# A change to a kernel

A Trainium2 kernel in Tile. Each change is traced through the code before it is run; then its result is given, and at the end why.

## The inputs

From the reference program:

~~~python
D_MODEL = 2048
BATCH = 1
SEQ = 256
DEPTH = 1
EPS = 1e-6
A_HEADS = 16
A_KV_HEADS = 4
A_HEAD_DIM = 64
A_WIDTH = A_HEADS * A_HEAD_DIM
A_KV_WIDTH = A_KV_HEADS * A_HEAD_DIM
WINDOW = 128
BLOCK = 128
ROT_DIM = A_HEAD_DIM // 4
ROPE_THETA = 500000.0
B_HEADS = 8
B_KEY_DIM = 128
B_VAL_DIM = 128
B_KEY_WIDTH = B_HEADS * B_KEY_DIM
B_WIDTH = B_HEADS * B_VAL_DIM
CHUNK = 64
FF_DIM = 5632
PLE_DIM = 256
SPLITS = (A_WIDTH, A_KV_WIDTH, A_KV_WIDTH, B_KEY_WIDTH, B_KEY_WIDTH, B_WIDTH, B_WIDTH, D_MODEL, D_MODEL)
IN_DIM = A_WIDTH + 2 * A_KV_WIDTH + 2 * B_KEY_WIDTH + 2 * B_WIDTH + 2 * D_MODEL
kernel_name = "hybrid_swa_sink_hgrn2_macaron_ple"
_drawn_inputs = setup_inputs
def setup_inputs(seed: int = 0) -> dict:
    key = jax.random.key(seed)
    ks = jax.random.split(key, 24)
    def nrm(k, shape, fan_in):
        return jax.random.normal(k, shape, jnp.float32) * fan_in ** -0.5
    def gain(k, shape):
        return 1.0 + 0.02 * jax.random.normal(k, shape, jnp.float32)
    return {
        "x": jax.random.normal(ks[0], (BATCH, SEQ, D_MODEL), jnp.float32),
        "p": jax.random.normal(ks[1], (DEPTH, BATCH, SEQ, PLE_DIM), jnp.float32),
        "positions": jnp.broadcast_to(jnp.arange(SEQ, dtype=jnp.int32), (BATCH, SEQ)),
        "ffn1_norm": gain(ks[2], (DEPTH, D_MODEL)),
        "ffn1_w_gate": nrm(ks[3], (DEPTH, D_MODEL, FF_DIM), D_MODEL),
        "ffn1_w_up": nrm(ks[4], (DEPTH, D_MODEL, FF_DIM), D_MODEL),
        "ffn1_w_down": nrm(ks[5], (DEPTH, FF_DIM, D_MODEL), FF_DIM),
        "mix_norm": gain(ks[6], (DEPTH, D_MODEL)),
        "w_in": nrm(ks[7], (DEPTH, D_MODEL, IN_DIM), D_MODEL),
        "attn_sinks": 0.5 * jax.random.normal(ks[8], (DEPTH, A_HEADS), jnp.float32),
        "hgrn_lower_bound": 0.1 * jax.random.normal(ks[9], (DEPTH + 1, B_KEY_WIDTH), jnp.float32),
        "hgrn_norm": gain(ks[10], (DEPTH, B_WIDTH)),
        "w_up_a": nrm(ks[11], (DEPTH, A_WIDTH, D_MODEL), A_WIDTH),
        "w_up_b": nrm(ks[12], (DEPTH, B_WIDTH, D_MODEL), B_WIDTH),
        "w_out": nrm(ks[13], (DEPTH, D_MODEL, D_MODEL), D_MODEL),
        "ffn2_norm": gain(ks[14], (DEPTH, D_MODEL)),
        "ffn2_w_gate": nrm(ks[15], (DEPTH, D_MODEL, FF_DIM), D_MODEL),
        "ffn2_w_up": nrm(ks[16], (DEPTH, D_MODEL, FF_DIM), D_MODEL),
        "ffn2_w_down": nrm(ks[17], (DEPTH, FF_DIM, D_MODEL), FF_DIM),
        "ple_norm": gain(ks[18], (DEPTH, D_MODEL)),
        "ple_w_gate": nrm(ks[19], (DEPTH, D_MODEL, D_MODEL), D_MODEL),
        "ple_w_proj": nrm(ks[20], (DEPTH, PLE_DIM, D_MODEL), PLE_DIM),
        "final_norm": gain(ks[21], (D_MODEL,)),
    }
def setup_inputs(seed=0):
    import zlib
    import numpy as np
    out = dict(_drawn_inputs(seed))
    spreads = {}
    factors = {'ffn1_norm': 6.663,
     'mix_norm': 6.206,
     'attn_sinks': 200.0,
     'hgrn_lower_bound': 8.0,
     'hgrn_norm': 24.31,
     'ffn2_norm': 25.191,
     'ple_norm': 200.0,
     'final_norm': 21.088,
     'p': 3.05,
     'ple_w_gate': 13.026,
     'ple_w_proj': 3.04}
    for name, (base, spread) in spreads.items():
        noise = np.random.default_rng([zlib.crc32(name.encode()), seed]).standard_normal(out[name].shape)
        drawn = base * np.exp(spread * noise) if base else spread * noise
        out[name] = __import__('jax').numpy.asarray(drawn.astype(out[name].dtype))
    for name, factor in factors.items():
        out[name] = (out[name] * factor).astype(out[name].dtype)
    return out
~~~

## The kernel

This version passes the check below. Parts that the changes do not touch are left out, as marked.

~~~python
import math
from contextlib import ExitStack
import numpy as np
import concourse.bass as bass
import concourse.tile as tile
from concourse import mybir
from concourse._compat import with_exitstack
F32 = mybir.dt.float32
F32R = mybir.dt.float32r
I32 = mybir.dt.int32
U8 = mybir.dt.uint8
AF = mybir.ActivationFunctionType
ALU = mybir.AluOpType
AX = mybir.AxisListType
P = 128
D = 2048
S = 256
KC = D // P
FF = 5632
# ... lines 20 to 25 stand in the diff
        self.tc, self.nc, self.pool = tc, tc.nc, pool
        self.order, self.aps = order, aps
        self.done = 0
        self.used = 0
        self.ready = {}
        self.delayed = []
        self.queues = [[], []]
    def later(self, n, fn):
        self.delayed.append([n, fn])
    def pump(self):
# ... lines 36 to 39 left out
        for _, fn in due:
            fn()
# ... lines 42 to 47 left out
    def drain(self):
        while self.delayed or any(self.queues):
            self.pump()
    def prep(self, parts=1):
# ... lines 52 to 56 left out
        src = self.aps[name]
        for j in idx:
            src = src[j]
        with self.tc.high_priority(offset=prio):
            raw = self.pool.tile([P, 1024], F32, tag="raw", name=f"raw{i}", bufs=6)
            hi = self.pool.tile([P, 1024], F32R, tag="whi", name=f"whi{i}", bufs=5)
            lo = self.pool.tile([P, 1024], F32R, tag="wlo", name=f"wlo{i}", bufs=5)
            n = 1024 // parts
            for p in range(parts):
                c = slice(p * n, (p + 1) * n)
                nc.sync.dma_start(raw[:, c], src[:, c])
                nc.scalar.copy(hi[:, c], raw[:, c])
                nc.vector.tensor_tensor(lo[:, c], raw[:, c], hi[:, c].bitcast(F32), op=ALU.subtract)
        self.ready[i] = (hi, lo)
    def next(self, key):
        i = self.used
        assert self.order[i] == key, (self.order[i], key)
        self.used += 1
        while self.done < min(i + 1 + AHEAD, len(self.order)):
# ... lines 76 to 87 stand in the diff
        order.append((name, tuple(idx)))
    def block(name, nb, kg1=8, kg0=0):
# ... lines 90 to 108 stand in the diff
            for h in (2 * j, 2 * j + 1):
                for w in ("w_f", "w_q"):
                    for hh in range(2):
# ... lines 112 to 127 stand in the diff
        block("ple_gate", nb)
    return order
@with_exitstack
def decoder_layer(ctx: ExitStack, tc: tile.TileContext, io, out):
    nc = tc.nc
    const = ctx.enter_context(tc.tile_pool(name="const", bufs=1))
    sb = ctx.enter_context(tc.tile_pool(name="sb", bufs=1))
    psum = ctx.enter_context(tc.tile_pool(name="psum", bufs=1, space=bass.MemoryType.PSUM))
    def acc(name):
        return psum.tile([P, 512], F32, tag="acc", name=name, bufs=4)
    def misc(shape, name):
        return psum.tile(shape, F32, tag="misc", name=name, bufs=4)
    counter = [0]
# ... lines 141 to 149 stand in the diff
    ident = const.tile([P, P], F32, name="ident")
    vecs = const.tile([P, 72], F32, name="vecs")
    ones = const.tile([P, P], F32, name="ones")
    nhalf = const.tile([P, 4], F32, name="nhalf")
    nc.gpsimd.memset(nhalf, -0.5)
    nc.gpsimd.memset(ones, 1.0)
    warm = const.tile([P, 4], F32, name="warm")
    nc.scalar.activation(warm, nhalf, AF.Silu)
# ... lines 158 to 165 stand in the diff
    def split_scaled(dst, src, g, vector=False):
        if vector:
            nc.vector.tensor_scalar(dst[:, 0], src, g, None, op0=ALU.mult)
        else:
            nc.scalar.activation(dst[:, 0], src, AF.Copy, scale=g)
        nc.vector.scalar_tensor_tensor(dst[:, 1], src, g, dst[:, 0].bitcast(F32), op0=ALU.mult, op1=ALU.subtract)
# ... lines 172 to 196 stand in the diff
    def broadcast_cols(r, stage):
        dg = gtile([P, 2, P], name="dg")
        ps = misc([P, S], uid("rb"))
        for t in range(2):
            nc.vector.tensor_scalar(dg[:, t], ident, r[:, t:t + 1], None, op0=ALU.mult)
            nc.tensor.matmul(ps[:, t * P:(t + 1) * P], ones, dg[:, t], start=True, stop=True)
        rB = sb.tile([P, S], F32, tag="rB", name=f"rB{stage}", bufs=1)
        nc.scalar.copy(rB, ps)
        return rB
    def block_a(name, nb, stat, kgs=8, kg0=0, bank=acc):
        ps = [bank(uid("pa")) for _ in range(2)]
        for j in range(kgs):
            parts = [v.rearrange("p (c n) -> p c n", c=2) for v in W.next((name, (kg0 + j, nb)))]
            mm_a(ps, parts, stat, j, (0, 1), j == kgs - 1)
        return ps
    def mm_a(ps, parts, stat, j, ts, last, cols=slice(0, 512)):
        hi, lo = (v[:, :, cols] for v in parts)
        for c in range(2):
            ks = stat(2 * j + c)
            for t in ts:
                tok = slice(t * P, (t + 1) * P)
                nc.tensor.matmul(ps[t], ks[:, 0, tok], hi[:, c], start=(j == 0 and c == 0), stop=False)
                nc.tensor.matmul(ps[t], ks[:, 1, tok], hi[:, c], start=False, stop=False)
        for c in range(2):
            ks = stat(2 * j + c)
# ... lines 222 to 237 stand in the diff
            hi, lo = W.next((name, (f, j)))
            hi, lo = (v.rearrange("p (c n) -> p c n", c=8) for v in (hi, lo))
            for c0 in (0, 4):
                k = 8 * j + c0
                mm_b(ps, hi[:, c0:c0 + 4], lo[:, c0:c0 + 4], lambda c: mov(k + c), k == 0, k + 4 == 8 * halves)
        return ps
    def mm_b(ps, hi, lo, mov, first, last):
        for c in range(4 - last):
            nc.tensor.matmul(ps, hi[:, c], mov(c), start=(first and c == 0), stop=False)
        for c in range(4):
            nc.tensor.matmul(ps[:, 0:S], lo[:, c], mov(c)[:, 0], start=False, stop=False)
        if last:
            nc.tensor.matmul(ps, hi[:, 3], mov(3), start=False, stop=True)
    def evac_b(dst, ps, rB=None):
        nc.scalar.copy(dst, ps[:, S:2 * S])
        nc.vector.tensor_tensor(dst, ps[:, 0:S], dst, op=ALU.add)
        if rB is not None:
            nc.vector.tensor_tensor(dst, dst, rB, op=ALU.mult)
# ... lines 256 to 331 stand in the diff
    sink = const.tile([P, 16], F32, name="sink")
    neg = const.tile([P, 1], F32, name="neg")
    hlb = const.tile([P, 8, 2], F32, name="hlb")
    pos = const.tile([P, 2], I32, name="pos")
    freq = const.tile([P, 8], F32, name="freq")
    lb = const.tile([P, 8], F32, name="lb")
    omlb = const.tile([P, 8], F32, name="omlb")
    cs = const.tile([P, 2, 2, 16], F32, name="cs")
    def mix_constants():
        for t_, n_ in ((cpT, "cpT"), (sink, "sink"), (hlb, "hlb"), (pos, "pos"), (freq, "freq")):
            load_in_order(t_, io[n_])
        nc.gpsimd.memset(neg, -3.0e38)
        wide = atile([P, 512], I32, name="wide")
        load_in_order(wide, io["masks"][:, 0:512])
        nc.vector.tensor_copy(lmask.rearrange("p a s -> p (a s)"), wide)
        wide = atile([P, P], I32, name="wide")
# ... lines 348 to 351 left out
        nc.vector.tensor_tensor(hlb, hlb, lmx.unsqueeze(2).to_broadcast([P, 8, 2]), op=ALU.subtract)
# ... lines 353 to 360 left out
        part = const.tile([P, 2, 8], F32, name="part")
# ... lines 362 to 368 left out
        for _ in range(5):
# ... lines 370 to 378 left out
        def less(a, src, n, mul, i):
            nc.vector.scalar_tensor_tensor(a, n, -pieces[i] * mul, src, op0=ALU.mult, op1=ALU.add)
        turns(big, ang, 4096.0)
        for i in range(4):
            less(part, part if i else ang, big, 4096.0, i)
        turns(rnd, part, 1.0)
        for of_big, i in ((1, 0), (1, 1), (1, 2), (0, 0), (0, 1), (1, 3), (0, 2), (1, 4), (0, 3), (1, 5), (0, 4), (0, 5)):
            less(ang, ang, big if of_big else rnd, 4096.0 if of_big else 1.0, i)
        turns(rnd, ang, 1.0)
        for i in range(6):
            less(ang, ang, rnd, 1.0, i)
        pi_lim = 3.1415925
        nc.vector.tensor_scalar(ang, ang, pi_lim, -pi_lim, op0=ALU.min, op1=ALU.max)
        nc.vector.scalar_tensor_tensor(rnd, ang, -1.0, ang, op0=ALU.mult, op1=ALU.max)
        nc.vector.tensor_scalar(rnd, rnd, -1.0, math.pi / 2, op0=ALU.mult, op1=ALU.add)
        for t in range(2):
            nc.scalar.activation(cs[:, t, 0, 0:8], rnd[:, t], AF.Sin)
# ... lines 396 to 413 stand in the diff
        for i in range(2):
            nc.vector.tensor_tensor(tmp[:, i, 0:heads], v, cs[:, t, i].unsqueeze(1).to_broadcast([P, heads, 16]), op=ALU.mult)
        nc.vector.tensor_tensor(v[:, :, 0:8], tmp[:, 0, 0:heads, 0:8], tmp[:, 1, 0:heads, 8:16], op=ALU.subtract)
        nc.vector.tensor_tensor(v[:, :, 8:16], tmp[:, 0, 0:heads, 8:16], tmp[:, 1, 0:heads, 0:8], op=ALU.add)
    kvn = []
# ... lines 419 to 426 stand in the diff
            nc.vector.tensor_copy(kd, n[:, 0:256].rearrange("p (h d) -> p h d", d=64).unsqueeze(2).to_broadcast([P, 4, 2, 64]))
# ... lines 428 to 434 stand in the diff
                nc.tensor.transpose(pt[:, g], kds[t][:, g].rearrange("p a d -> p (a d)"), ident)
            for i in range(2):
# ... lines 437 to 450 stand in the diff
                nc.tensor.transpose(pt[:, i], ns[t][:, i * P:(i + 1) * P], ident)
            for i in range(2):
                nc.scalar.copy(qT[i][:, :, t * P:(t + 1) * P], pt[:, 2 * i:2 * i + 2])
            yield
        for i in range(2):
            for t in range(2):
# ... lines 457 to 464 stand in the diff
        banks = [misc([P, 2, S], uid("sc")) for _ in range(2)]
        for j in range(2):
            for par in range(2):
                part = slice(par * 64, par * 64 + 64)
                nc.tensor.matmul(banks[par][:, j, 0:n], qT[part, j, tok], kT[g // 2][part, g % 2, 0:n], start=True, stop=True)
        for par in range(2):
            sp = s[:, par::2]
            ps = banks[par]
            nc.scalar.copy(sp, ps[:, :, t * P:t * P + P])
            other = ps[:, :, 0:P] if t else neg.unsqueeze(1).to_broadcast([P, 2, P])
            nc.vector.copy_predicated(sp, pmask.unsqueeze(1).to_broadcast([P, 2, P]), other)
        st = sb.tile([P, 4, 4], F32, tag="stat", name=uid("st"), bufs=4)
        snk = sink[:, 4 * g:4 * g + 4]
        mx, sm, es = st[:, 0], st[:, 1], st[:, 2]
        nc.vector.tensor_reduce(mx, s, axis=AX.X, op=ALU.max)
        nc.vector.scalar_tensor_tensor(mx, mx, 0.125, snk, op0=ALU.mult, op1=ALU.max)
        nc.vector.tensor_tensor(es, snk, mx, op=ALU.subtract)
        nc.vector.tensor_scalar(mx, mx, -1.0, None, op0=ALU.mult)
        for hh in range(4):
# ... lines 484 to 487 left out
        nc.vector.tensor_tensor(s, s, sm.unsqueeze(2).to_broadcast([P, 4, P]), op=ALU.mult)
# ... lines 489 to 491 left out
        pt = misc([P, 4, P], uid("pt"))
        for hh in range(4):
            nc.tensor.transpose(pt[:, hh], s[:, hh], ident)
        cur = gtile([P, 4, P], name="cur")
        if t == 0:
            nc.scalar.copy(cur, pt)
        else:
            prev = gtile([P, 4, P], name="prev")
            nc.vector.tensor_tensor(cur, pt, cpT[:, 0].unsqueeze(1).to_broadcast([P, 4, P]), op=ALU.mult)
            nc.vector.tensor_tensor(prev, pt, cpT[:, 1].unsqueeze(1).to_broadcast([P, 4, P]), op=ALU.mult)
        yield
        yield
        po = misc([P, 2, P], uid("po"))
        col = slice(256 + g * 64, 256 + g * 64 + 64)
        for par in range(2):
            dst = po[par * 64:par * 64 + 64]
            nc.tensor.matmul(dst, kvn[t][:, col], cur[:, par::2], start=True, stop=(t == 0))
# ... lines 509 to 521 stand in the diff
        nc.vector.tensor_tensor(zq, zq, sg, op=ALU.mult)
        for i in range(2):
            h = slice(2 * j + i, 2 * j + i + 1)
            nc.vector.tensor_scalar(zp[:, i], zp[:, i], omlb[:, h], lb[:, h], op0=ALU.mult, op1=ALU.add)
# ... lines 526 to 532 stand in the diff
        nc.gpsimd.memset(sT[64:128], 0.0)
        yield
        yield
        yield
        for li in range(-1, len(LEVELS)):
            l = LEVELS[li] if li >= 0 else 1
            ps = misc([P, 4, 64], uid("lv"))
            for i in range(4):
                if l < 64:
                    for a in range(2):
# ... lines 543 to 553 left out
            else:
                half = lambda v, u: v.rearrange("p (n u l) -> p n u l", u=2, l=l)[:, :, u, :]
# ... lines 556 to 558 left out
                nc.vector.tensor_tensor(half(q, 1), half(q, 1), tot[0].to_broadcast([P, n, l]), op=ALU.mult)
                if l < 64:
                    nc.vector.tensor_tensor(tot[1], tot[1], tot[0], op=ALU.mult)
            yield
        for a in range(2):
            c = slice(a * 64, a * 64 + 64)
            nc.scalar.copy(sT[c, :, c], sc[c])
        ps = misc([P, 2, P], uid("lx"))
        for i in range(2):
            c = i * S
            nc.tensor.matmul(ps[:, i], k[:, c:c + P], q[:, c + P:c + S], start=True, stop=True)
        nc.scalar.copy(sX, ps)
    def hgrn_out(j):
        sT, sX = sTs.pop(j)
        po = misc([P, 4, P], uid("ho"))
# ... lines 574 to 582 stand in the diff
            nc.scalar.activation(o[:, i], po[:, i], AF.Square, accum_out=ss[:, i:i + 1])
# ... lines 584 to 693 stand in the diff
    for j in range(8):
        hi, lo = W.next(("ple_gate", (j, 3)))
        pieces.append([v.rearrange("p (c n) -> p c n", c=2) for v in (hi, lo)])
        if j < 4:
            for c in range(2):
                mm_a([quads[t][c] for t in range(2)], pieces[j], hstat, j, (0, 1), False, halves[c])
    for t in range(2):
        for c, cols in enumerate(halves):
            for j in range(4, 8):
                mm_a([q[c] for q in quads], pieces[j], hstat, j, (t,), j == 7, cols)
            with tc.high_priority(offset=2000):
                gate_add(t, 3, quads[t][c], pp[t][:, cols], cols)
        for c, cols in enumerate(halves):
            square_sum(ss[:, t, 3 + c:4 + c], x[t][3][:, cols])
            nc.vector.tensor_tensor(x[t][3][:, cols], x[t][3][:, cols], fn[3][:, cols], op=ALU.mult)
        r = inv_rms(ss[:, t:t + 1], f"end{t}")
        for nb in range(4):
            rows = out[t * P:(t + 1) * P, nb * 512:(nb + 1) * 512]
            if nb % 2 == 0:
                nc.vector.tensor_scalar(x[t][nb], x[t][nb], r[:, 0:1], None, op0=ALU.mult)
            else:
                nc.scalar.activation(x[t][nb], x[t][nb], AF.Copy, scale=r[:, 0:1])
            nc.sync.dma_start(rows, x[t][nb])
# ... lines 717 to 725 stand in the diff
def _masks():
    i = np.arange(P)
    s, t = i[:, None] % 64, i[None, 0:64]
    lm = [s == t]
    for l in LEVELS:
        lm.append((s // (2 * l) == t // (2 * l)) & (s % (2 * l) < l) & (t % (2 * l) >= l))
    lm = np.concatenate(lm + [i[None, :] > i[:, None]], axis=1).astype(np.int32)
    cp = np.stack([i[:, None] <= i[None, :], i[:, None] > i[None, :]], 1).astype(np.float32)
    return lm, cp
def _layout(a):
# ... lines 736 to 752 stand in the diff
    d["w_q"] = _pack_b(w[:, 1536:2560])
# ... lines 754 to 764 stand in the diff
    d["hlb"] = a["hgrn_lower_bound"].reshape(2, 8, P).transpose(2, 1, 0)
    d["fn"] = np.broadcast_to(a["final_norm"][None, :], (P, D))
    d["masks"], d["cpT"] = _masks()
    d["ident"] = np.eye(P, dtype=np.float32)
    d["freq"] = np.broadcast_to(
        np.power(np.float32(500000.0), -np.arange(0, 16, 2, dtype=np.float32) / np.float32(16))[None, :], (P, 8)
    )
    return {k: np.ascontiguousarray(v) for k, v in d.items()}
def kernel(**inputs):
# ... lines 774 to 776 left out
    arrays, io = {}, {}
    for name, arr in _layout(inputs).items():
        arrays[f"in_{name}"] = arr
        io[name] = nc.dram_tensor(f"in_{name}", arr.shape, mybir.dt.from_np(arr.dtype), kind="ExternalInput").ap()
# ... lines 781 to 785 left out
~~~

## The check

Each version is built for the chip and then run in the instruction-level simulator with its race detector on. The run must end, and the outputs must be finite and agree with the reference within bounds. A version can fail by a data race, a semaphore race, a deadlock, NaN or inf, wrong values, a read of memory that it has not written, or a refusal by the build. The simulator fills memory that was never written with NaN and refuses most reads of bytes that still belong to an earlier tile. Tile gives a tile its slot at its first write; tiles of one tag take their slots in the order in which the code first writes them, while other ready work may be reordered; a deadlock over slots is found when the kernel is built.

## Change 1, to the kernel above

~~~diff
--- before.py
+++ after.py
@@ -20,6 +20,7 @@
 EPS = 1e-6
 LEVELS = (1, 2, 4, 8, 16, 32, 64)
 AHEAD = 4
+ACTS = 17
 PRIO = 3000
 class Weights:
     def __init__(self, tc, pool, order, aps):
@@ -76,12 +77,12 @@
             self.prep()
         self.pump()
         return self.ready.pop(i)
-FF_SLICES = [(0, 24), (24, 44)]
+FF_SLICES = [(0, 6), (6, 11)]
 MIX = (
     ("fq", 0), ("fq", 1), ("i", 0), ("og", 0), ("kv", 0), ("fq", 2),
     ("q", 0), ("fq", 3), ("q", 1), ("i", 1), ("og", 1),
 )
-GLOOK = 2
+GATES = ((0, 1), (), (2,), (3,))
 def weight_order():
     order = []
     def add(name, *idx):
@@ -90,19 +91,12 @@
         for kg in range(kg0, kg1):
             add(name, kg, nb)
     def ffn(n):
-        if n == 1:
-            for kg in range(4):
-                for hf in range(2):
-                    add("start", kg, hf)
         for a, b in FF_SLICES:
             for c in range(a, b):
-                if n == 1 and c < 2:
-                    continue
-                for w in ("gate", "up"):
-                    for h in range(2):
-                        add(f"ffn{n}_{w}", c, h)
-            for fp in range(8):
-                block(f"ffn{n}_down", fp, b // 4, a // 4)
+                block(f"ffn{n}_gate", c)
+                block(f"ffn{n}_up", c)
+            for nb in range(4):
+                block(f"ffn{n}_down", nb, 2 * b, 2 * a)
     ffn(1)
     for what, j in MIX:
         if what == "fq":
@@ -112,16 +106,14 @@
                         add(w, h, hh)
         else:
             block({"i": "w_i", "kv": "w_kv", "q": "w_qa", "og": "w_og"}[what], j)
-    for f in range(-GLOOK, KC):
-        if f + GLOOK < KC:
-            for w in ("w_ga", "w_gb"):
-                for hh in range(2):
-                    add(w, f + GLOOK, hh)
-        if f >= 0:
-            add("w_ua", f, 0)
-            add("w_ub", f, 0)
-    for fp in range(8):
-        block("w_out", fp, 4)
+    for nb in range(4):
+        for g in GATES[nb]:
+            block("w_ga", g)
+            block("w_gb", g)
+        block("w_ua", nb, 4)
+        block("w_ub", nb, 4)
+    for nb in range(4):
+        block("w_out", nb)
     ffn(2)
     for nb in range(4):
         block("ple_proj", nb, 1)
@@ -141,9 +133,9 @@
     def uid(s):
         counter[0] += 1
         return f"{s}_{counter[0]}"
-    def atile(shape=(P, 2, S), dt=F32R, name="act"):
-        return sb.tile(list(shape), dt, tag="act", name=uid(name), bufs=32)
-    def etile(shape=(P, 2, S), name="e"):
+    def atile(shape=(P, 2, 2, S), dt=F32R, name="act"):
+        return sb.tile(list(shape), dt, tag="act", name=uid(name), bufs=ACTS)
+    def etile(shape=(P, 512), name="e"):
         return sb.tile(list(shape), F32, tag="e", name=uid(name), bufs=4)
     def gtile(shape=(P, 2, S), name="g"):
         return sb.tile(list(shape), F32, tag="g", name=uid(name), bufs=3)
@@ -158,8 +150,7 @@
     nc.scalar.dma_start(vecs, io["vecs"])
     gains = {n: vecs[:, i * KC:(i + 1) * KC] for i, n in enumerate(("ffn1", "mix", "ffn2", "ple"))}
     hgain = vecs[:, 64:72]
-    xT = [sb.tile([P, 2, S], F32, tag=f"xT{i}", name=f"xT{i}") for i in range(8)]
-    xc = lambda f: xT[f // 2][:, f % 2]
+    x = [[sb.tile([P, 512], F32, tag=f"x{t}{nb}", name=f"x{t}{nb}") for nb in range(4)] for t in range(2)]
     W = Weights(tc, sb, weight_order(), io)
     def new_hT(stage):
         return [sb.tile([P, 4, 2, S], F32R, tag=f"hT{g}", name=f"hT{stage}{g}") for g in range(4)]
@@ -172,25 +163,9 @@
     def square_sum(ss, src):
         junk = etile([P, 512], name="junk")
         nc.scalar.activation(junk[:, 0:src.shape[1]], src, AF.Square, accum_out=ss)
-    def add_squares(ssq, src, first):
-        if first:
-            nc.scalar.activation(ssq, src, AF.Square)
-        else:
-            sq = gtile([P, 2, S], name="sq")
-            nc.scalar.activation(sq, src, AF.Square)
-            nc.vector.tensor_tensor(ssq, ssq, sq, op=ALU.add)
-    def token_sums(ssq):
-        ps = misc([P, 2, 2], uid("sq"))
-        nc.vector.tensor_tensor(ssq[:, 0], ssq[:, 0], ssq[:, 1], op=ALU.add)
-        for t in range(2):
-            nc.tensor.matmul(ps[:, t], ssq[:, 0, t * P:(t + 1) * P], ones[:, 0:2], start=True, stop=True)
-        return ps[:, :, 0:1]
     def inv_rms(ss, stage):
         r = const.tile([P, ss.shape[1]], F32, name=f"rstd{stage}")
-        if ss.shape[2] > 1:
-            nc.vector.tensor_reduce(r, ss, axis=AX.X, op=ALU.add)
-        else:
-            nc.vector.tensor_copy(r.unsqueeze(2), ss)
+        nc.vector.tensor_reduce(r, ss, axis=AX.X, op=ALU.add)
         nc.vector.tensor_scalar(r, r, 1.0 / D, EPS, op0=ALU.mult, op1=ALU.add)
         nc.gpsimd.tensor_tensor(r, r, nhalf[:, 0:ss.shape[1]], op=ALU.pow)
         return r
@@ -222,16 +197,6 @@
             for t in ts:
                 tok = slice(t * P, (t + 1) * P)
                 nc.tensor.matmul(ps[t], ks[:, 0, tok], lo[:, c], start=False, stop=(last and c == 1))
-    def pair_b(name, fp, mov, kg0, kg1):
-        ps = [acc(uid("pp")) for _ in range(2)]
-        for kg in range(kg0, kg1):
-            hi, lo = (v.rearrange("p (j c n) -> p j c n", j=2, c=4) for v in W.next((name, (kg, fp))))
-            for j in range(2):
-                mm_b(ps[j], hi[:, j], lo[:, j], lambda c: mov(4 * (kg - kg0) + c), kg == kg0, kg == kg1 - 1)
-        return ps
-    def add_to_x(f, ps, scale):
-        for half in range(2):
-            nc.vector.scalar_tensor_tensor(xc(f), ps[:, half * S:(half + 1) * S], scale, xc(f), op0=ALU.mult, op1=ALU.add)
     def chunk_b(name, f, mov, halves=2):
         ps = acc(uid("pb"))
         for j in range(halves):
@@ -256,76 +221,87 @@
     def split(dst, src):
         nc.scalar.copy(dst[:, 0], src)
         nc.vector.tensor_tensor(dst[:, 1], src, dst[:, 0].bitcast(F32), op=ALU.subtract)
-    def ffn(n, hT, rB_of, on_pair):
-        rB = None
-        mov = lambda k: hT[k // 4][:, k % 4]
-        early = {}
-        if n == 1:
-            banks = [acc(uid("st")) for _ in range(4)]
-            for kg in range(4):
-                for hf in range(2):
-                    hi, lo = W.next(("start", (kg, hf)))
-                    hi, lo = (v.rearrange("p (j c n) -> p j c n", j=2, c=4) for v in (hi, lo))
-                    for j in range(2):
-                        mm_b(banks[2 * hf + j], hi[:, j], lo[:, j], lambda c: mov(4 * kg + c), kg == 0, kg == 3)
-            early = {0: banks[0:2], 1: banks[2:4]}
-        for si, (a, b) in enumerate(FF_SLICES):
-            acts = []
+    def transpose_split(dst, srcs, kp):
+        pt = misc([P, 2, S], uid("tp"))
+        for c in range(2):
+            for t in range(2):
+                i = 2 * kp + c
+                nc.tensor.transpose(pt[:, c, t * P:(t + 1) * P], srcs[t][:, i * P:(i + 1) * P], ident)
+        nc.scalar.copy(dst[:, :, 0], pt)
+        nc.vector.tensor_tensor(dst[:, :, 1], pt, dst[:, :, 0].bitcast(F32), op=ALU.subtract)
+    def ffn(n, hT, r_of, on_block):
+        stat = lambda k: hT[k // 4][:, k % 4]
+        for a, b in FF_SLICES:
+            acts = {}
             for c in range(a, b):
-                pg = early[c][0] if c in early else chunk_b(f"ffn{n}_gate", c, mov)
-                e = etile(name="ff")
-                evac_b(e[:, 0], pg, rB)
-                if rB is not None:
-                    nc.scalar.activation(e[:, 0], e[:, 0], AF.Silu)
-                pu = early[c][1] if c in early else chunk_b(f"ffn{n}_up", c, mov)
-                if rB is None:
-                    rB = rB_of()
-                    nc.vector.tensor_tensor(e[:, 0], e[:, 0], rB, op=ALU.mult)
-                    nc.scalar.activation(e[:, 0], e[:, 0], AF.Silu)
-                evac_b(e[:, 1], pu, rB)
-                nc.vector.tensor_tensor(e[:, 1], e[:, 0], e[:, 1], op=ALU.mult)
-                at = atile()
-                split(at, e[:, 1])
-                acts.append(at)
-            for fp in range(8):
-                ps = pair_b(f"ffn{n}_down", fp, lambda k: acts[k], a // 4, b // 4)
-                for i in range(2):
-                    add_to_x(2 * fp + i, ps[i], 0.5)
-                if si == len(FF_SLICES) - 1:
-                    on_pair(fp)
+                pg = block_a(f"ffn{n}_gate", c, stat)
+                r = r_of()
+                e = [etile(name="ff") for _ in range(2)]
+                for t in range(2):
+                    nc.scalar.activation(e[t], pg[t], AF.Silu, scale=r[:, t:t + 1])
+                pu = block_a(f"ffn{n}_up", c, stat)
+                for t in range(2):
+                    nc.vector.scalar_tensor_tensor(e[t], pu[t], r[:, t:t + 1], e[t], op0=ALU.mult, op1=ALU.mult)
+                for kp in range(2):
+                    acts[2 * c + kp] = at = atile()
+                    W.later(3 + kp, lambda at=at, e=e, kp=kp: transpose_split(at, e, kp))
+            for nb in range(4):
+                ps = block_a(f"ffn{n}_down", nb, lambda k: acts[2 * a + k // 2][:, k % 2], 2 * (b - a), 2 * a)
+                for t in range(2):
+                    nc.vector.scalar_tensor_tensor(x[t][nb], ps[t], 0.5, x[t][nb], op0=ALU.mult, op1=ALU.add)
+                if b == FF_SLICES[-1][1]:
+                    on_block(nb)
     def next_stage(stage, gain):
-        ssq = atile([P, 2, S], F32, name="ssq")
+        ss = const.tile([P, 2, 4], F32, name=f"ss{stage}")
         hT = new_hT(stage)
         r = []
-        def on_pair(fp):
+        def chunks(nb, kp):
+            pt = misc([P, 2, S], uid("tx"))
             for c in range(2):
-                f = 2 * fp + c
-                split_scaled(hT[f // 4][:, f % 4], xc(f), gain[:, f:f + 1], vector=(c == 1))
-            add_squares(ssq, xT[fp], fp == 0)
-            if fp == 7:
-                W.later(4, lambda: r.append(inv_rms(token_sums(ssq), stage)))
-        return hT, on_pair, r
+                for t in range(2):
+                    i = 2 * kp + c
+                    nc.tensor.transpose(pt[:, c, t * P:(t + 1) * P], x[t][nb][:, i * P:(i + 1) * P], ident)
+            for c in range(2):
+                f = 4 * nb + 2 * kp + c
+                split_scaled(hT[nb][:, 2 * kp + c], pt[:, c], gain[:, f:f + 1])
+        def on_block(nb):
+            for kp in range(2):
+                W.later(2 + kp, lambda kp=kp: chunks(nb, kp))
+            for t in range(2):
+                square_sum(ss[:, t, nb:nb + 1], x[t][nb])
+            if nb == 3:
+                r.append(inv_rms(ss, stage))
+        return hT, on_block, r
     hT = new_hT("f1")
-    ssq = atile([P, 2, S], F32, name="ssq")
+    ss = const.tile([P, 2, 4], F32, name="ssf1")
     def load_xt(i):
-        nc.sync.dma_start(xT[i], io["xT"][:, 2 * i:2 * i + 2, :])
+        xt = gtile(name="xt")
+        nc.sync.dma_start(xt, io["xT"][:, 2 * i:2 * i + 2, :])
         for c in range(2):
             k = 2 * i + c
-            split_scaled(hT[k // 4][:, k % 4], xc(k), gains["ffn1"][:, k:k + 1], vector=(c == 1 and i < 3))
+            split_scaled(hT[k // 4][:, k % 4], xt[:, c], gains["ffn1"][:, k:k + 1], vector=(c == 1 and i < 3))
+    def load_in_order(dst, src):
+        tc.keep_in_program_order(nc.sync.dma_start(dst, src))
     load_xt(0)
     W.prep(parts=2)
     load_xt(1)
-    for i in range(2, 8, 2):
+    for i in range(2, 5):
         W.prep()
         load_xt(i)
-        load_xt(i + 1)
-    def load_in_order(dst, src):
-        tc.keep_in_program_order(nc.sync.dma_start(dst, src))
+    for i in range(5, 8):
+        W.later(i - 4, lambda i=i: load_xt(i))
+    def load_x(t, nb):
+        load_in_order(x[t][nb], io["x"][t, nb])
+        square_sum(ss[:, t, nb:nb + 1], x[t][nb])
     load_in_order(ident, io["ident"])
-    for i in range(8):
-        W.later(4 + i // 2, lambda i=i: add_squares(ssq, xT[i], i == 0))
-    def rB_first():
-        return broadcast_cols(inv_rms(token_sums(ssq), "f1"), "f1")
+    for nb in range(4):
+        for t in range(2):
+            W.later(5 + 2 * nb + t, lambda t=t, nb=nb: load_x(t, nb))
+    first = []
+    def r_first():
+        if not first:
+            first.append(inv_rms(ss, "f1"))
+        return first[0]
     lmask = const.tile([P, 8, 64], U8, name="lmask")
     pmask = const.tile([P, P], U8, name="pmask")
     cpT = const.tile([P, 2, P], F32, name="cpT")
@@ -396,18 +372,21 @@
             nc.scalar.activation(cs[:, t, 1, 0:8], ang[:, t], AF.Sin)
             nc.vector.tensor_copy(cs[:, t, :, 8:16], cs[:, t, :, 0:8])
     W.later(60, mix_constants)
-    mhT, on_pair, mrs = next_stage("mx", gains["mix"])
-    ffn(1, hT, rB_first, on_pair)
+    mhT, on_block, mrs = next_stage("mx", gains["mix"])
+    ffn(1, hT, r_first, on_block)
     hT = mhT
-    mr = rB = None
+    mr = mrs[0]
+    rB = []
+    W.later(4, lambda: rB.append(broadcast_cols(mr, "mx")))
     mov_h = lambda k: hT[k // 4][:, k % 4]
-    def nat(ps, t, func=AF.Copy):
-        d = atile([P, 512], F32, name="nat")
-        nc.scalar.activation(d, ps[t], func, scale=mr[:, t:t + 1])
+    def nat(ps, func=AF.Copy):
+        d = atile([P, 2, 512], F32, name="nat")
+        for t in range(2):
+            nc.scalar.activation(d[:, t], ps[t], func, scale=mr[:, t:t + 1])
         return d
     vb, og = {}, {}
-    out_b = [None] * 8
-    out_a = [None] * 8
+    out_b = [None] * 4
+    out_a = [None] * 4
     def rope(q, t, heads):
         v = q.rearrange("p (h d) -> p h d", d=64)[:, 0:heads, 0:16]
         tmp = gtile([P, 2, 8, 16], name="rope")
@@ -419,8 +398,9 @@
     kT = []
     def kv_block(ps):
         kds = []
-        for t in range(2):
-            n = nat(ps, t)
+        both = nat(ps)
+        for t in range(2):
+            n = both[:, t]
             kvn.append(n)
             rope(n, t, 4)
             kd = etile([P, 4, 2, 64], name="kd")
@@ -428,7 +408,8 @@
             kds.append(kd)
         yield
         yield
-        kT.extend(atile([P, 2, S], F32, name="kT") for _ in range(2))
+        k2 = atile(dt=F32, name="kT")
+        kT.extend(k2[:, i] for i in range(2))
         for t in range(2):
             pt = misc([P, 4, P], uid("kt"))
             for g in range(4):
@@ -437,14 +418,14 @@
                 nc.scalar.copy(kT[i][:, :, t * P:(t + 1) * P], pt[:, 2 * i:2 * i + 2])
             yield
     def q_block(ps, j):
-        ns = []
-        for t in range(2):
-            n = nat(ps, t)
-            rope(n, t, 8)
-            ns.append(n)
-        yield
-        yield
-        qT = [atile([P, 2, S], F32, name="qT") for _ in range(2)]
+        both = nat(ps)
+        ns = [both[:, t] for t in range(2)]
+        for t in range(2):
+            rope(ns[t], t, 8)
+        yield
+        yield
+        q2 = atile(dt=F32, name="qT")
+        qT = [q2[:, i] for i in range(2)]
         for t in range(2):
             pt = misc([P, 4, P], uid("qt"))
             for i in range(4):
@@ -457,8 +438,7 @@
                 W.queues[1].append(attend(qT[i], 2 * j + i, t))
     def attend(qT, g, t):
         if t == 0:
-            for pr in range(2):
-                out_a[2 * g + pr] = atile(name="oa")
+            out_a[g] = atile(name="oa")
         s = etile([P, 4, P], name="s")
         tok = slice(t * P, (t + 1) * P)
         n = P * (t + 1)
@@ -509,13 +489,15 @@
             if t == 1:
                 nc.tensor.matmul(dst, kvn[0][:, col], prev[:, par::2], start=False, stop=True)
         for pr in range(2):
-            o = out_a[2 * g + pr]
+            o = out_a[g][:, pr]
             nc.scalar.copy(o[:, 0, tok], po[:, pr])
             nc.vector.tensor_tensor(o[:, 1, tok], po[:, pr], o[:, 0, tok].bitcast(F32), op=ALU.subtract)
     sTs = {}
-    def hgrn_scores(zf, zq, j):
-        zp = atile([P, 2, S], F32, name="zp")
-        sg = etile(name="sg")
+    def hgrn_scores(z, j):
+        zf, zq = z[:, 0], z[:, 1]
+        zs = atile(dt=F32, name="zs")
+        zp = zs[:, 0]
+        sg = etile([P, 2, S], name="sg")
         nc.scalar.activation(zp, zf, AF.Sigmoid)
         nc.scalar.activation(zf, zf, AF.Sigmoid, scale=-1.0)
         nc.scalar.activation(sg, zq, AF.Sigmoid)
@@ -526,7 +508,7 @@
             nc.vector.tensor_scalar(zf[:, i], zf[:, i], omlb[:, h], None, op0=ALU.mult)
         k, q, f = (v.rearrange("p a s -> p (a s)") for v in (zf, zq, zp))
         sc = sb.tile([P, 4, 64], F32, tag="sc", name=uid("sc"), bufs=2)
-        sT = atile([P, 4, P], F32, name="sT")
+        sT = zs[:, 1].rearrange("p a (b c) -> p (a b) c", c=P)
         sX = sb.tile([P, 2, P], F32, tag="sX", name=uid("sX"), bufs=4)
         sTs[j] = (sT, sX)
         nc.gpsimd.memset(sc, 0.0)
@@ -574,9 +556,9 @@
         nb = j // 2
         col = [slice(((2 * j + i) % 4) * P, ((2 * j + i) % 4) * P + P) for i in range(2)]
         for i in range(2):
-            nc.tensor.matmul(po[:, 2 * i], sT[:, 2 * i], vb[nb, 0][:, col[i]], start=True, stop=True)
-            nc.tensor.matmul(po[:, 2 * i + 1], sT[:, 2 * i + 1], vb[nb, 1][:, col[i]], start=True, stop=False)
-            nc.tensor.matmul(po[:, 2 * i + 1], sX[:, i], vb[nb, 0][:, col[i]], start=False, stop=True)
+            nc.tensor.matmul(po[:, 2 * i], sT[:, 2 * i], vb[nb][:, 0, col[i]], start=True, stop=True)
+            nc.tensor.matmul(po[:, 2 * i + 1], sT[:, 2 * i + 1], vb[nb][:, 1, col[i]], start=True, stop=False)
+            nc.tensor.matmul(po[:, 2 * i + 1], sX[:, i], vb[nb][:, 0, col[i]], start=False, stop=True)
         o = etile([P, 4, P], name="ho")
         ss = sb.tile([P, 4], F32, tag="hss", name=uid("hss"), bufs=2)
         for i in range(4):
@@ -584,110 +566,90 @@
         nc.vector.tensor_scalar(ss, ss, 1.0 / P, EPS, op0=ALU.mult, op1=ALU.add)
         nc.gpsimd.tensor_tensor(ss, ss, nhalf, op=ALU.pow)
         for i in range(4):
-            nc.vector.scalar_tensor_tensor(o[:, i], po[:, i], ss[:, i:i + 1], og[nb, i % 2][:, col[i // 2]], op0=ALU.mult, op1=ALU.mult)
+            nc.vector.scalar_tensor_tensor(o[:, i], po[:, i], ss[:, i:i + 1], og[nb][:, i % 2, col[i // 2]], op0=ALU.mult, op1=ALU.mult)
         yield
         yield
         yield
         pt = misc([P, 2, S], uid("hp"))
         for i in range(4):
             nc.tensor.transpose(pt[:, i // 2, (i % 2) * P:(i % 2) * P + P], o[:, i], ident)
+        out_b[j] = atile(name="ob")
         for i in range(2):
             h = 2 * j + i
-            out_b[h] = atile(name="ob")
-            split_scaled(out_b[h], pt[:, i], hgain[:, h:h + 1])
+            split_scaled(out_b[j][:, i], pt[:, i], hgain[:, h:h + 1])
     for what, j in MIX:
         if what == "fq":
-            zf, zq = (atile([P, 2, S], F32, name=n) for n in ("zf", "zq"))
+            z = atile(dt=F32, name="z")
             for i in range(2):
-                evac_b(zf[:, i], chunk_b("w_f", 2 * j + i, mov_h), rB)
-                ps = chunk_b("w_q", 2 * j + i, mov_h)
-                if mr is None:
-                    mr = mrs[0]
-                    rB = broadcast_cols(mr, "mx")
-                    nc.vector.tensor_tensor(zf[:, i], zf[:, i], rB, op=ALU.mult)
-                evac_b(zq[:, i], ps, rB)
-            W.queues[0].append(hgrn_scores(zf, zq, j))
+                pf = chunk_b("w_f", 2 * j + i, mov_h)
+                pq = chunk_b("w_q", 2 * j + i, mov_h)
+                evac_b(z[:, 0, i], pf, rB[0])
+                evac_b(z[:, 1, i], pq, rB[0])
+            W.queues[0].append(hgrn_scores(z, j))
         elif what == "i":
-            ps = block_a("w_i", j, mov_h)
-            for t in range(2):
-                vb[j, t] = nat(ps, t)
+            vb[j] = nat(block_a("w_i", j, mov_h))
         elif what == "og":
-            ps = block_a("w_og", j, mov_h)
-            for t in range(2):
-                og[j, t] = nat(ps, t, AF.Silu)
+            og[j] = nat(block_a("w_og", j, mov_h), AF.Silu)
             W.queues[0].extend(hgrn_out(h) for h in (2 * j, 2 * j + 1))
         elif what == "kv":
             W.queues[1].append(kv_block(block_a("w_kv", j, mov_h)))
         elif what == "q":
             W.queues[1].append(q_block(block_a("w_qa", j, mov_h), j))
-    def gate(name, f):
-        sg = sb.tile([P, S], F32, tag="sg", name=uid("sg"), bufs=6)
-        evac_b(sg, chunk_b(name, f, mov_h), rB)
-        nc.scalar.activation(sg, sg, AF.Sigmoid)
-        return sg
-    merged = []
+    mT = {}
     sga, sgb = {}, {}
-    for f in range(-GLOOK, KC):
-        if f + GLOOK < KC:
-            sga[f + GLOOK] = gate("w_ga", f + GLOOK)
-            sgb[f + GLOOK] = gate("w_gb", f + GLOOK)
-        if f >= 0:
-            if f == 0:
-                W.drain()
-            e = etile(name="mg")
-            evac_b(e[:, 0], chunk_b("w_ua", f, lambda k: out_a[k], halves=1))
-            nc.vector.tensor_tensor(e[:, 0], e[:, 0], sga.pop(f), op=ALU.mult)
-            evac_b(e[:, 1], chunk_b("w_ub", f, lambda k: out_b[k], halves=1))
-            nc.vector.tensor_tensor(e[:, 1], e[:, 1], sgb.pop(f), op=ALU.mult)
-            nc.vector.tensor_tensor(e[:, 0], e[:, 0], e[:, 1], op=ALU.add)
-            m = atile(name="mT")
-            split(m, e[:, 0])
-            merged.append(m)
-    fhT, on_pair, frs = next_stage("f2", gains["ffn2"])
-    for fp in range(8):
-        ps = pair_b("w_out", fp, lambda k: merged[k], 0, 4)
-        for i in range(2):
-            add_to_x(2 * fp + i, ps[i], 1.0)
-        on_pair(fp)
-    hT, on_pair, prs = next_stage("pl", gains["ple"])
-    ffn(2, fhT, lambda: broadcast_cols(frs[0], "f2"), on_pair)
-    praw = atile([P, 2, S], F32, name="praw")
+    fhT, on_block, frs = next_stage("f2", gains["ffn2"])
+    for nb in range(4):
+        for g in GATES[nb]:
+            sga[g] = nat(block_a("w_ga", g, mov_h), AF.Sigmoid)
+            sgb[g] = nat(block_a("w_gb", g, mov_h), AF.Sigmoid)
+        if nb == 0:
+            W.drain()
+        a, b = sga.pop(nb), sgb.pop(nb)
+        e = [etile(name="mg") for _ in range(2)]
+        pa = block_a("w_ua", nb, lambda k: out_a[k // 2][:, k % 2], 4)
+        for t in range(2):
+            nc.vector.tensor_tensor(e[t], pa[t], a[:, t], op=ALU.mult)
+        pb = block_a("w_ub", nb, lambda k: out_b[k // 2][:, k % 2], 4)
+        for t in range(2):
+            nc.vector.tensor_tensor(b[:, t], pb[t], b[:, t], op=ALU.mult)
+            nc.vector.tensor_tensor(e[t], e[t], b[:, t], op=ALU.add)
+        for kp in range(2):
+            mT[2 * nb + kp] = m = atile(name="mT")
+            W.later(3 + kp, lambda m=m, e=e, kp=kp: transpose_split(m, e, kp))
+    for nb in range(4):
+        ps = block_a("w_out", nb, lambda k: mT[k // 2][:, k % 2])
+        for t in range(2):
+            nc.vector.tensor_tensor(x[t][nb], ps[t], x[t][nb], op=ALU.add)
+        on_block(nb)
+    hT, on_block, prs = next_stage("pl", gains["ple"])
+    ffn(2, fhT, lambda: frs[0], on_block)
+    praw = gtile(name="praw")
     nc.scalar.dma_start(praw, io["pT"])
-    pT = [atile(name="pT") for _ in range(2)]
+    pT = atile(name="pT")
     for c in range(2):
-        split(pT[c], praw[:, c])
+        split(pT[:, c], praw[:, c])
     fn = []
-    for nb in range(4):
-        f_ = atile([P, 512], F32, name="fn")
-        nc.scalar.dma_start(f_, io["fn"][:, nb * 512:(nb + 1) * 512])
-        fn.append(f_)
+    for i in range(2):
+        f_ = atile([P, 2, 512], F32, name="fn")
+        for c in range(2):
+            nc.scalar.dma_start(f_[:, c], io["fn"][:, (2 * i + c) * 512:(2 * i + c + 1) * 512])
+            fn.append(f_[:, c])
     ss = const.tile([P, 2, 5], F32, name="ssend")
-    x = [[atile([P, 512], F32, name="xn") for _ in range(4)] for _ in range(2)]
-    def natural(t, nb):
-        pt = misc([P, 4, P], uid("xn"))
-        for i in range(4):
-            nc.tensor.transpose(pt[:, i], xc(4 * nb + i)[:, t * P:(t + 1) * P], ident)
-        nc.vector.tensor_copy(x[t][nb], pt.rearrange("p a b -> p (a b)"))
-    for nb in range(4):
-        for t in range(2):
-            W.later(3 + 2 * nb + t, lambda t=t, nb=nb: natural(t, nb))
     hstat = lambda k: hT[k // 4][:, k % 4]
     def gate_add(t, nb, pg, pp, c):
         sg = gtile([P, 512], name="sgp")
         nc.scalar.activation(sg[:, c], pg, AF.Sigmoid, scale=pr[:, t:t + 1])
         nc.vector.tensor_tensor(sg[:, c], pp, sg[:, c], op=ALU.mult)
         nc.vector.tensor_tensor(x[t][nb][:, c], sg[:, c], x[t][nb][:, c], op=ALU.add)
-    pr = None
+    pr = prs[0]
     for nb in range(3):
-        pp = block_a("ple_proj", nb, lambda k: pT[k], kgs=1, bank=lambda n: misc([P, 512], n))
+        pp = block_a("ple_proj", nb, lambda k: pT[:, k], kgs=1, bank=lambda n: misc([P, 512], n))
         pg = block_a("ple_gate", nb, hstat)
-        if pr is None:
-            pr = prs[0]
         for t in range(2):
             gate_add(t, nb, pg[t], pp[t], slice(0, 512))
             square_sum(ss[:, t, nb:nb + 1], x[t][nb])
             nc.vector.tensor_tensor(x[t][nb], x[t][nb], fn[nb], op=ALU.mult)
-    pp = block_a("ple_proj", 3, lambda k: pT[k], kgs=1, bank=lambda n: misc([P, 512], n))
+    pp = block_a("ple_proj", 3, lambda k: pT[:, k], kgs=1, bank=lambda n: misc([P, 512], n))
     quads = [[(acc(uid("pa")) if t == 0 else misc([P, 512], uid("pa")))[:, 0:256] for _ in range(2)] for t in range(2)]
     halves = [slice(0, 256), slice(256, 512)]
     pieces = []
@@ -717,9 +679,6 @@
 def _pack_a(w):
     k, n = w.shape
     return w.reshape(k // 256, 2, P, n // 512, 512).transpose(0, 3, 2, 1, 4).reshape(k // 256, n // 512, P, 1024)
-def _pack_p(w):
-    k, f = w.shape
-    return w.reshape(k // 512, 4, P, f // 256, 2, P).transpose(0, 3, 2, 4, 1, 5).reshape(k // 512, f // 256, P, 1024)
 def _pack_b(w):
     k, f = w.shape
     return w.reshape(k // 1024, 8, P, f // P, P).transpose(3, 0, 2, 1, 4).reshape(f // P, k // 1024, P, 1024)
@@ -736,17 +695,15 @@
     a = {k: np.asarray(v) for k, v in a.items()}
     d = {}
     x = a["x"][0]
+    d["x"] = x.reshape(2, P, 4, 512).transpose(0, 2, 1, 3)
     d["xT"] = x.T.reshape(KC, P, S).transpose(1, 0, 2)
     d["pT"] = a["p"][0, 0].T.reshape(2, P, S).transpose(1, 0, 2)
     d["pos"] = a["positions"][0].reshape(2, P).T
     cols = [a[n][0].reshape(KC, P).T for n in ("ffn1_norm", "mix_norm", "ffn2_norm", "ple_norm")]
     d["vecs"] = np.concatenate(cols + [a["hgrn_norm"][0].reshape(8, P).T], axis=1)
     for n in (1, 2):
-        d[f"ffn{n}_gate"] = _pack_b(a[f"ffn{n}_w_gate"][0])
-        d[f"ffn{n}_up"] = _pack_b(a[f"ffn{n}_w_up"][0])
-        d[f"ffn{n}_down"] = _pack_p(a[f"ffn{n}_w_down"][0])
-    both = np.stack([a[n][0][:, 0:256].reshape(4, 4, P, 2, P) for n in ("ffn1_w_gate", "ffn1_w_up")])
-    d["start"] = both.transpose(1, 4, 3, 0, 2, 5).reshape(4, 2, P, 1024)
+        for part in ("gate", "up", "down"):
+            d[f"ffn{n}_{part}"] = _pack_a(a[f"ffn{n}_w_{part}"][0])
     w = a["w_in"][0]
     d["w_qa"] = _pack_a(w[:, 0:1024])
     d["w_kv"] = _pack_a(w[:, 1024:1536])
@@ -754,11 +711,11 @@
     d["w_f"] = _pack_b(w[:, 2560:3584])
     d["w_i"] = _pack_a(w[:, 3584:4608])
     d["w_og"] = _pack_a(w[:, 4608:5632])
-    d["w_ga"] = _pack_b(w[:, 5632:7680])
-    d["w_gb"] = _pack_b(w[:, 7680:9728])
-    d["w_ua"] = _pack_b(a["w_up_a"][0])
-    d["w_ub"] = _pack_b(a["w_up_b"][0])
-    d["w_out"] = _pack_p(a["w_out"][0])
+    d["w_ga"] = _pack_a(w[:, 5632:7680])
+    d["w_gb"] = _pack_a(w[:, 7680:9728])
+    d["w_ua"] = _pack_a(a["w_up_a"][0])
+    d["w_ub"] = _pack_a(a["w_up_b"][0])
+    d["w_out"] = _pack_a(a["w_out"][0])
     d["ple_gate"] = _pack_a(a["ple_w_gate"][0])
     d["ple_proj"] = _pack_a(a["ple_w_proj"][0])
     d["sink"] = np.broadcast_to(a["attn_sinks"][0][None, :], (P, 16))
~~~

### Trace

1. Hunks in order:
- `ACTS = 17` is added for the tag `act`.
- `FF_SLICES` becomes (0,6),(6,11), `GATES` replaces `GLOOK`, and `weight_order` moves to 512-column blocks.
- `atile` becomes `(P,2,2,S)` with 17 slots; `etile` becomes `[P,512]`.
- `xT` becomes natural-layout `x[t][nb]`.
- `add_squares`, `token_sums`, `pair_b`, `add_to_x` and the tag `sg` go; `inv_rms` reduces `ss` `[P,2,4]`.
- `transpose_split`, a new `ffn` and a new `next_stage` come in, with delayed transposes.
- The start-up loads `x` through delayed `load_x`; `r_first` replaces `rB_first`.
- The mix tiles are paired; `rB` becomes a delayed list.
- The gate, `w_up` and `w_out` stages use `block_a`, with tiles `mT`.
- The tail reads `x` directly; `natural` goes.
- The host side drops `_pack_p` and uses `_pack_a`.

2. SBUF space. An `act` slot was 2·256·4 = 2048 B and 32 of them took 65536 B. It is now 2·2·256·4 = 4096 B, and 17 take 69632 B, so growth is 4096 B. Tag `sg` freed 6·1024 = 6144 B. The tags `x{t}{nb}` hold 8·2048 B, as `xT` did. An `etile` stays at 2048 B. The total falls, apart from a few small `ss` tiles.

3. Weight order against use. `block(f"ffn{n}_down", nb, 2*b, 2*a)` adds kg 2a..2b-1. `block_a(..., 2 * (b - a), 2 * a)` asks for `(kg0 + j, nb)`, the same keys: 0..11, then 12..21. `_pack_a` on a 5632×2048 matrix gives 22×4 tiles. Gate and up give 8×11 tiles, with c in 0..10. `GATES` order matches the loop, nb=0 taking g=0 and 1. The `assert` holds at these places.

4. Do `act` slots run out in the merge? At nb=3 the live tiles are four `out_a`, four `out_b`, `mT` 0..5, and the two gates: 16 of 17. `mT` 6 and 7 are first written after the last `w_ub` read is issued, when `out_a`, `out_b` and the gates have no reader left. In ffn slice 0, 12 acts are live. The exact mix-stage peak depends on left-out queue lines, but nothing printed shows 18 live.

5. New operands. `transpose_split` reads PSUM on ScalarE, and once as a VectorE input beside an SBUF input; both are allowed. `scalar_tensor_tensor(e[t], pu[t], r[:, t:t+1], e[t])` has one PSUM tensor. The `misc` tile `[P,2,S]` is 2048 B, one bank; each transpose is a complete write, so later ones do not need earlier written-bits.

6. `hgrn_scores` puts `sT` into `zs[:, 1]`, a [P,2,256] region viewed as [P,4,128]: 2048 B both ways. `zp` is `zs[:, 0]`, which is disjoint. `sT[64:128]` is cleared by the memset, and the `sT[c, :, c]` copies fill two quadrants. Partitions 0..63 of columns 64..127 would need a clear in a left-out line; the diff does not touch that part.

7. Who writes `ss` before `inv_rms(ss, "f1")`? The only writer is `load_x`, through `square_sum(ss[:, t, nb:nb + 1], x[t][nb])`. It is registered by `W.later(5 + 2 * nb + t, ...)`. The delays are 5,6 for nb=0, 7,8 for nb=1, 9,10 for nb=2, and 11,12 for nb=3.

8. When is it read? In `ffn`, at c=0: `pg = block_a(f"ffn{n}_gate", c, stat)` and then at once `r = r_of()`. `block_a` with kgs=8 makes 8 calls of `W.next`, and each shows one `self.pump()`. So `r_first` runs after 8 pumps. The countdown itself is in left-out lines of `pump`; taken as one per pump, deadlines 9 to 12 are still ahead.

9. Is one per pump supported by printed code? The old program used `W.later(4 + i // 2, ...)`, at most 7, and read `ssq` in `rB_first` after 8 `start` calls. It used `W.later(4, ...)` for `mrs`, and read `mrs[0]` after four calls, two each of `w_f` and `w_q`. Both fit one per call exactly. `prep` could add pumps only through its left-out lines. On this reading `ss[:, :, 2:4]` has no writer in program order before the `tensor_reduce` that sums all four columns.

10. Could scheduling rescue it? Tile orders by the order in which code traces accesses: a write traced after the read becomes a write-after-read and must follow it. `ss` is a fresh const tile with no memset, so columns 2 and 3 hold the NaN fill. `first` caches `r`, so every Silu of ffn1 uses it.

11. Second place: the mix hand-over. `on_block(3)` registers `chunks(3,0)` at 2 and `chunks(3,1)` at 3. The next user is `chunk_b("w_f", 0, mov_h)`, whose second half, after the second `W.next`, reads k = 8..15. `mov_h(14)` is `hT[3][:, 2]`, written by `chunks(3,1)` on the third pump. So k=14 and 15 are read before their write too, from bytes last used by the `f1` tile of tag `hT3`. The earlier code called `split_scaled` directly in `on_pair`, which is why it had no such gap.

12. Other delayed work. `rB` at 4 is read after four calls, which fits. `load_xt(5..7)` at 1..3 fills k=10..15, read at j=5..7, after pumps 6..8: closed. `mT[6]` at 3 and `mT[7]` at 4 precede j=6 and j=7: closed. `transpose_split` of the last acts, at 3 and 4, precedes j=10 and 11 (or 8 and 9) of the down block. ffn2 and ple consume chunks 14 and 15 at j=7, after pump 8 or later.

13. Weighing. Layout, space and PSUM use come out sound. Two reads come before their writes: `ss` columns 2 and 3 after the first gate block, on every schedule, then `hT[3]` chunks 14 and 15. The first is met earliest, and its nature is a read of never-written memory. The remaining doubt is the unseen countdown. The forecast is a failure by reading unwritten memory.

Verdict before the run: it reads memory that it has not written, or goes out of bounds (chance of passing: 10 in 100).

### Result

The version read memory that it had not written, or went out of bounds.

~~~text
RuntimeError: Attempt to read data for sbuf tensor ssf1_85 (id: 23) accessed memory that's partially uninitialized
~~~

## Trying a fix

Steps 7 to 10 found it: `ssf1_85` is `ss` under the name `ssf1`, read by `inv_rms` after 8 pumps, with columns 2 and 3 unwritten. The loads need deadlines of at most 8. Step 11's `chunks(3,1)` needs its write by pump 2, so that delay also moves.

~~~diff
--- before.py
+++ after.py
@@ -267,5 +267,5 @@
         def on_block(nb):
             for kp in range(2):
-                W.later(2 + kp, lambda kp=kp: chunks(nb, kp))
+                W.later(1 + kp, lambda kp=kp: chunks(nb, kp))
             for t in range(2):
                 square_sum(ss[:, t, nb:nb + 1], x[t][nb])
@@ -297,5 +297,5 @@
     for nb in range(4):
         for t in range(2):
-            W.later(5 + 2 * nb + t, lambda t=t, nb=nb: load_x(t, nb))
+            W.later(4 + nb, lambda t=t, nb=nb: load_x(t, nb))
     first = []
     def r_first():
~~~

The loads now fall due at pumps 4 to 7, before `r_first` after pump 8; the last chunks come at pumps 1 and 2, before k = 8..15 of `w_f`. No tile is added, so space and the 17 `act` slots stand. Earlier transposes could meet a shortage of `misc` slots, yet each of these is evacuated at once. The unseen countdown likely takes one per pump. A later fault in unreached code is the main doubt. Chance of passing: 84 in 100.

The patched version passed the check.

The pass bears out the first fault: with the delays at 4 to 7, `ss` is fully written before `r_first`. It tested both hunks together, so the second fault rests on the code's count, and both rest on one count per pump, whose lines are left out. The patched version was not run on a chip. The patch cures the order. It gives up one pump of slack between `on_block` and its transposes in every stage, and spreads the `x` loads over four pumps in place of eight.

## Why change 1 failed

The deciding rule comes from the code: a delayed writer must be traced before its reader, since a write traced later is only ordered after the read. Before the change the largest delay of such a writer, 7, stayed below the eight calls ahead of the read; the change raised it to 12, and the read still came after eight calls. A chip would be harmed too: it would sum whatever bytes stood in those columns, and `first` caches that scale for all of ffn1.

The trace in hindsight. Steps 7 and 8 decided it. Step 9 rested on the left-out body of `pump`; the message and the pass agree with one count per pump. Its word "exactly" holds for the delay of 4 against four calls only; the delay of 7 left one of eight calls to spare. Step 4's mix-stage peak and step 6's remaining quadrant rest on left-out lines, but `ACTS = 17` and the code of `hgrn_scores` stand in the patched version, which passed. Step 6 is wrong that this quadrant needs a clear: its partitions are the keys of tokens 0 to 63 and its columns the queries of tokens 64 to 127 of a block, so it must hold scores, and only the opposite quadrant is zero by causality. Step 11's second fault recounts, yet no run shows it: the first fault stopped the failing version, and the patch mended both at once. Its phrase about bytes of the old tile agrees with the code: the tag `hT3` has one slot, in a pool of `bufs=1`, and the `f1` tile held it before.

To carry over. When writers are deferred by a call count and a change alters a delay, defers a write that was direct, moves the first reader or alters how many calls precede it, count the calls from the registration of each writer to the first read of what it writes, and compare them with its delay.
